# A change to a kernel

A Trainium2 kernel in raw Bass. Each change is traced through the code before it is run; then its result is given, and at the end why.

## The inputs

From the reference program:

~~~python
D_MODEL = 1024
BATCH = 1
SEQ = 1024
DEPTH = 1
MIX_WIDTH = D_MODEL
CONV_WIDTH = MIX_WIDTH // 2
CONV_GROUPS = 8
CONV_K = 3
RET_WIDTH = MIX_WIDTH - CONV_WIDTH
RET_HEADS = 4
RET_HEAD_DIM = RET_WIDTH // RET_HEADS
RET_CHUNK = 128
ROPE_BASE = 10000.0
D_FF = 4 * D_MODEL
NORM_EPS = 1e-6
IN_COLS = 3 * CONV_WIDTH + 4 * RET_WIDTH
DEPTH_2 = 2
N_MIXERS = 2
CONV_K_2 = 4
EPS = 1e-6
M_INNER = 2 * D_MODEL
M_HEADS = 4
M_DV = M_INNER // M_HEADS
M_DK = M_DV // 2
M_CHUNK = 64
R_WIDTH = 3 * D_MODEL // 2
R_BLOCKS = 8
R_BS = R_WIDTH // R_BLOCKS
LRU_C = 8.0
N_A = (DEPTH_2 + 1) // 2
N_B = DEPTH_2 // 2
_drawn_inputs = setup_inputs
def setup_inputs(seed=0):
    out = dict(first_inputs(seed))
    for name, value in second_inputs(seed + 1).items():
        if name != "x":
            out[name + "_2"] = value
    return out
def setup_inputs(seed=0):
    import zlib
    import numpy as np
    out = dict(_drawn_inputs(seed))
    spreads = {}
    factors = {'m_b_i_2': 64.0,
     'm_skip_2': 3.599,
     'r_b_a_2': 39.77,
     'r_b_x_2': 23.819,
     'm_norm_w_2': 3.074}
    for name, (base, spread) in spreads.items():
        noise = np.random.default_rng([zlib.crc32(name.encode()), seed]).standard_normal(out[name].shape)
        drawn = base * np.exp(spread * noise) if base else spread * noise
        out[name] = __import__('jax').numpy.asarray(drawn.astype(out[name].dtype))
    for name, factor in factors.items():
        out[name] = (out[name] * factor).astype(out[name].dtype)
    return out
~~~

## The kernel

This version passes the check below. Parts that the changes do not touch are left out, as marked.

~~~python
from contextlib import ExitStack
import concourse.bass as bass
from concourse import mybir
F32 = mybir.dt.float32
F32R = mybir.dt.float32r
ACT = mybir.ActivationFunctionType
ALU = mybir.AluOpType
ds = bass.ds
P = 128
D = 1024
S = 1024
KT = D // P
HALF = 512
# ... lines 14 to 16 left out
CHUNK = 128
CONSTS = 9 * 16
NCH = S // CHUNK
RET_COL = 1536
FF_BLOCKS = 8
M_HEADS = 4
M_INNER = 2048
MT = M_INNER // P
DV = 512
DK = 256
VT = DV // P
KK = DK // P
ROWS = M_HEADS * NCH
R_WIDTH = 1536
R_TILES = R_WIDTH // P
R_PAIRS = 4
# ... lines 33 to 54 left out
    at, out = 0, {}
# ... lines 56 to 59 left out
UNIT0, UNITS = first_of(2)
# ... lines 61 to 65 left out
def slot_uses(first, per, i, k):
    return first // 2 + (per // 2) * i + k // 2
VEC = [("n1g", KT), ("n2g", KT), ("n3g", KT), ("n4g", KT), ("n5g", KT), ("n6g", KT),
       ("cnw", 3 * CONV_TILES), ("cng", CONV_TILES), ("rng", RET_HEADS), ("zeta", RET_HEADS),
       ("chunk_decay", RET_HEADS), ("mcw", 4 * MT), ("mcb", MT), ("mnw", MT), ("msk", MT),
       ("rcw", 4 * R_TILES), ("rcb", R_TILES), ("rba", R_TILES), ("rbx", R_TILES),
       ("lam", R_TILES)]
VEC_AT = {}
VEC_N = 0
for _name, _n in VEC:
# ... lines 76 to 85 stand in the diff
def from1(n):
    return n + 1
def from16(n):
    return n + 16
def build(nc, d):
    ctx = ExitStack()
    with ctx:
        def dram(name, shape):
            return nc.dram_tensor(name, shape, F32, kind="Internal").ap()
        by_name = {}
# ... lines 96 to 106 left out
        o_kept = dram("o_kept", (MT, P, S))
        zn_kept = dram("zn_kept", (MT, P, S))
        zs_kept = dram("zs_kept", (MT, P, S))
# ... lines 110 to 130 left out
        raw = keep("w_raw", [P, 2, 1024])
        wh = keep("w_hi", [P, 2, 1024], F32R)
        wl = keep("w_lo", [P, 2, 1024], F32R)
        ident = keep("ident", [P, P])
        identr = keep("identr", [P, P], F32R)
        ones = keep("ones", [P, P])
        eps = keep("eps", [P, 1])
        zero = keep("zero", [P, 1])
        onesr = keep("onesr", [P, 4], F32R)
# ... lines 140 to 187 left out
        GXh = put("m_x_hi", [P, VT, S], F32R)
        GXl = put("m_x_lo", [P, VT, S], F32R)
        Vh = put("m_v_hi", [P, NCH, DV], F32R)
        Vl = put("m_v_lo", [P, NCH, DV], F32R)
        Mqh = put("m_q_hi", [P, KK, S], F32R)
        Mql = put("m_q_lo", [P, KK, S], F32R)
        Mkh = put("m_k_hi", [P, KK, S], F32R)
        Mkl = put("m_k_lo", [P, KK, S], F32R)
        Cf = put("m_c", [P, KK, 514])
        Ch = put("m_c_hi", [P, KK, 514], F32R)
        Cl = put("m_c_lo", [P, KK, 514], F32R)
        negmask = put("negmask", [P, P])
        cols = put("cols", [P, 5, ROWS])
        hc = put("head_cols", [P, 6, NCH])
        dlb = put("dlb", [P, ROWS])
        num = put("m_num", [P, DV])
        dcol = put("m_dcol", [P, 8])
        bst = put("m_bst", [P, 8])
        mst = put("m_mst", [P, 4])
        c_at = [U_AT - 2 * 4 * S, U_AT - 4 * S]
        Msh = place("m_s_hi", [P, S], F32R, at=c_at[0])[0]
        Msl = place("m_s_lo", [P, S], F32R, at=c_at[1])[0]
        ab_at = U_AT - 4 * 4 * S
        t1 = place("m_t1", [P, DV], F32, at=ab_at)[0]
        hh = place("m_hh", [P, DV], F32, at=ab_at + 2048)[0]
        yy = place("m_y", [P, DV], F32, at=ab_at + 4096)[0]
        och = put("m_och", [P, VT, CHUNK])
        znc = put("m_znc", [P, VT, CHUNK])
        zsc = put("m_zsc", [P, VT, CHUNK])
# ... lines 217 to 225 left out
        gone = put("gone", [ROWS, P])
# ... lines 227 to 237 left out
        PJ = ctx.enter_context(nc.psum_tensor("proj", [P, 2, 1024], F32))
        AX = ctx.enter_context(nc.psum_tensor("aux", [P, 2, 1024], F32))
        consts = sem("consts")
        consts_r = sem("consts_r")
        w_loaded = [sem("w_loaded0"), sem("w_loaded1")]
        w_rounded = sem("w_rounded")
        w_split = [sem("w_split0"), sem("w_split1")]
        w_used = [sem("w_used0"), sem("w_used1")]
# ... lines 246 to 260 left out
        g_ready = sem("g_ready")
        x_scaled = sem("x_scaled")
        def use(phase, i, k):
            return slot_uses(UNIT0[phase], UNITS_OF[phase], i, k)
# ... lines 265 to 268 left out
        NORMS = ["norm1", "norm2", "norm3", "norm4", "norm5", "norm6"]
        GAINS = dict(norm1="n1g", norm2="n2g", norm3="n3g", norm4="n4g", norm5="n5g", norm6="n6g")
        SOURCE = dict(norm1=("read", 0, 0), norm2=("conv_down", 0, 0), norm3=("ffn", FF_BLOCKS - 1, 4),
                      norm5=("mlstm", M_HEADS - 1, 8), norm6=("lru", R_PAIRS - 1, 12))
# ... lines 273 to 290 left out
        c = sems("c_pad c_0 c_1 c_2 c_y c_sq c_rstd c_n")
        f_sq = sem("f_sq")
        m = sems("m_pad m_c0 m_c1 m_c2 m_conv m_xc m_zn m_zs st_xm st_xc st_zn st_zs st_o "
# ... lines 294 to 302 left out
        def _(sp):
            for t in range(8):
                if t >= 2:
                    sp.wait_ge(pj_full[t % 2], t // 2)
                sp.dma_start((B, C)[t % 2][:, :], d["x"][t * P:(t + 1) * P, :]) \
                    .then_inc(xt_loaded[t % 2], 16)
            def load(phase, i, k, src, width):
                n = use(phase, i, k)
                sp.wait_ge(w_split[k % 2], from1(n))
                dst = raw[:, k % 2, :].rearrange("p (t n) -> p t n", n=width)[:, 0:src.shape[1], 0:src.shape[2]]
                sp.dma_start(dst, src).then_inc(w_loaded[k % 2], 16)
# ... lines 314 to 319 left out
            sp.wait_ge(x_spilled, 16)
            sp.wait_ge(g_ready, GREADY["ret"] + RET_HEADS)
            sp.dma_start(X[:, :, :], x_kept).then_inc(x_back, 16)
# ... lines 323 to 334 left out
            with sp.Fori(0, MT // 2) as i:
                for jj in range(2):
                    for k in range(3):
                        load("inner", i, jj * 3 + k, m_in[:, :, ds(i * 256 + (k * M_INNER + jj * P), P)], P)
            with sp.Fori(0, M_HEADS) as i:
                for k in range(2):
                    load("mlstm", i, k, m_v[:, ds(i * VT + 2 * k, 2), :], DV)
                for kept, q in ((xm_kept, 0), (xc_kept, 1)):
                    for t in range(VT):
                        u = 4 * q + t
                        if u >= 2:
                            sp.wait_ge(h["h_xsplit"], 8 * i + u - 1)
                        elif u == 0:
                            for s in ("st_xm", "st_xc", "st_zn", "st_zs", "st_o"):
                                sp.wait_ge(m[s], from16(16 * MT))
                            sp.wait_ge(h["h_done"], from1(NCH * i))
                        sp.dma_start((A, B)[t % 2][:, :], kept[ds(i * VT + t, 1), :, :].rearrange("a p s -> (a p) s")) \
                            .then_inc(h["h_x%d" % (t % 2)], 16)
                load("mlstm", i, 2, m_q[:, ds(i * VT, VT), :], DK)
# ... lines 354 to 365 stand in the diff
                for k in range(3):
                    load("lru", i, k, r_in[:, :, ds(i * 384 + k * P, P)], P)
                for k, w in ((3, d["gate_a"]), (4, d["gate_x"])):
                    load("lru", i, k, w[ds(i, 1), :, :].rearrange("a p (t n) -> (a p) t n", n=P), P)
                for k in range(3):
                    load("lru", i, 5 + k, r_in[:, :, ds(i * 384 + (R_WIDTH + k * P), P)], P)
                load_down("lru", i, 8, r_out, i * RT, RT)
            for t in range(8):
                sp.wait_ge(pj_free[t % 2], tile("write", 0, t) + 1)
                sp.dma_start(d["out"][t * P:(t + 1) * P, :], (B, C)[t % 2][:, :]).then_inc(out_stored[t % 2], 16)
            for s in out_stored:
                sp.wait_ge(s, 64)
        @block.gpsimd
# ... lines 379 to 393 stand in the diff
            mm = nc.tensor.matmul
            def mm3(out, lh, ll, rh, rl, start, stop, closes=None):
                first = mm(out, lh, rh, start=start, stop=False)
                if closes is not None:
                    first.then_inc(w_used[closes], 1)
                mm(out, lh, rl, start=False, stop=False)
                return mm(out, ll, rh, start=False, stop=stop)
            def start_unit(phase, i, k):
                pe.wait_ge(w_split[k % 2], from1(use(phase, i, k) + 1))
            def start_tile(phase, i, k):
# ... lines 404 to 406 left out
            def project(phase, i, k, p, xh, xl, kts, width, col, waits=None, closes=True):
                s = k % 2
                start_tile(phase, i, p)
                for kt in range(kts):
                    if waits is not None:
                        pe.wait_ge(*waits(kt))
                    at = kt * width + col
                    for j in range(2):
                        tok = slice(j * HALF, (j + 1) * HALF)
                        ins = mm3(PJ[:, p % 2, tok], wh[:, s, at:at + P], wl[:, s, at:at + P],
                                  xh[:, kt, tok], xl[:, kt, tok], kt == 0, kt == kts - 1,
                                  1 - s if closes and kt == 0 and j == 0 else None)
                ins.then_inc(pj_full[p % 2], 1)
            def up(phase, i, k, p, waits=None):
                start_unit(phase, i, k)
                project(phase, i, k, p, Uh, Ul, KT, P, 0, waits)
            def down(phase, i, k0, p0, gh, gl, kts, ready=None):
                for k in range(4):
                    start_unit(phase, i, k0 + k)
                    for j in range(2):
                        first = k == 0 and j == 0 and ready is not None
                        project(phase, i, k0 + k, p0 + 2 * k + j, gh, gl, kts, 256, j * P,
                                (lambda kt: (g_ready, ready + kt + 1)) if first else None, j == 0)
            def norm_sums(phase):
                first = 8 * NORMS.index(phase)
                for j in range(2):
                    start_aux(phase, 0, j)
                for t in range(KT):
                    pe.wait_ge(sq_ready, first + t + 1)
                    for j in range(2):
                        ins = mm(AX[:, j, 0:HALF], ones[:, :], (A, B)[t % 2][:, j * HALF:(j + 1) * HALF],
                                 start=t == 0, stop=t == KT - 1)
                        if t == KT - 1:
                            ins.then_inc(ax_full[j], 1)
                        elif j == 1:
                            ins.then_inc(sq_used, 1)
            u_wait = lambda phase: (lambda kt: (u_ready, UREADY[phase] + kt + 1))
            pe.wait_ge(consts, CONSTS)
            pe.wait_ge(consts_r, 4)
            for t in range(8):
                pe.wait_ge(xt_loaded[t % 2], 16 * (t // 2 + 1))
                start_tile("read", 0, t)
                for kt in range(KT):
                    ins = nc.tensor.transpose(PJ[:, t % 2, kt * P:(kt + 1) * P],
                                              (B, C)[t % 2][:, kt * P:(kt + 1) * P], ident[:, :])
# ... lines 452 to 530 left out
            mm(AX[:, 1, 0:ROWS], ones[0:ROWS, :], gdiag[:, :], start=True, stop=True).then_inc(ax_full[1], 1)
            with pe.Fori(0, M_HEADS) as i:
# ... lines 533 to 535 left out
                    start_tile("mlstm", i, p)
# ... lines 537 to 546 left out
                start_aux("mlstm", i, 0)
                pe.wait_ge(h["h_diag"], i + 1)
                for j in range(2):
                    tok = slice(j * HALF, (j + 1) * HALF)
                    mm(AX[:, 0, tok], ones[:, :], Dt[:, tok], start=True, stop=False).then_inc(w_used[j], 1)
                for j in range(2):
                    ins = mm(AX[:, 0, j * HALF:(j + 1) * HALF], ident[:, :],
                             negmask[:, :].unsqueeze(1).broadcast_to([P, 4, P]), start=False, stop=True)
                ins.then_inc(ax_full[0], 1)
                pe.wait_ge(h["h_xsplit"], 8 * i + 8)
                for k in range(2):
                    start_unit("mlstm", i, 2 + k)
                    for j in range(2):
                        project("mlstm", i, 2 + k, 4 + 2 * k + j, GXh, GXl, VT, DK, j * P,
                                closes=k == 1 and j == 0)
                start_aux("mlstm", i, 1)
                for kk in range(KK):
                    pe.wait_ge(pj_free[kk], tile("mlstm", i, 6 + kk) + 1)
                for n in range(NCH):
                    at = slice(n * P, (n + 1) * P)
                    for kk in range(KK):
                        ins = mm3(AX[:, 1, at], Mkh[:, kk, at], Mkl[:, kk, at], Mqh[:, kk, at], Mql[:, kk, at],
                                  kk == 0, kk == KK - 1)
                ins.then_inc(ax_full[1], 1)
                for kk in range(KK):
                    start_aux("mlstm", i, 2 + kk)
                    for n in range(NCH):
                        at = slice(n * P, (n + 1) * P)
                        mm(AX[:, kk, at], Mkh[:, kk, at], identr[:, :], start=True, stop=False)
                        ins = mm(AX[:, kk, at], Mkl[:, kk, at], identr[:, :], start=False, stop=True)
                    ins.then_inc(ax_full[kk], 1)
                for s in range(2):
                    pe.wait_ge(pj_free[s], tile("mlstm", i, 6 + s) + 1)
# ... lines 580 to 623 stand in the diff
            with pe.Fori(0, R_PAIRS) as i:
                for k in range(3):
                    up("lru", i, k, k, u_wait("norm5") if k == 0 else None)
                pe.wait_ge(l["l_xclo"], from1(3 * i + 3))
                for k in range(2):
                    s = (3 + k) % 2
                    start_unit("lru", i, 3 + k)
                    for t in range(RT):
                        qs = [q for q, (_, b) in enumerate(GATE_TILES) if b == t]
                        p = 3 + 3 * k + t
                        start_tile("lru", i, p)
                        for q in qs:
                            for j in range(2):
                                tok = slice(j * HALF, (j + 1) * HALF)
                                ins = mm3(PJ[:, p % 2, tok], wh[:, s, q * P:(q + 1) * P],
                                          wl[:, s, q * P:(q + 1) * P], XCh[:, GATE_TILES[q][0], tok],
# ... lines 640 to 644 left out
                down("lru", i, 8, 12, G3h, G3l, RT, GREADY["lru"] + 3 * i)
# ... lines 646 to 654 left out
        def _(act):
            raise_starts(act, "act")
            def fn(out, in_, func, scale=1.0, bias=0.0):
                return nc.scalar.activation(out, in_, func, bias=bias, scale=scale)
            def norm(phase):
                first = 8 * NORMS.index(phase)
# ... lines 661 to 673 left out
                for j in range(2):
                    at = slice(j * HALF, (j + 1) * HALF)
                    act.wait_ge(ax_full[j], aux(phase, 0, j) + 1)
                    fn(C[:, at], AX[:, j, 0:HALF], ACT.Ln, 1.0 / D, eps[:, 0:1]).then_inc(ax_free[j], 1)
                    act.wait_ge(ax_free[j], aux(phase, 0, j) + 1)
                    fn(Dt[:, at], C[:, at], ACT.Exp, -0.5).then_inc(rstd_ready, 1)
                if phase in UREADY:
                    for t in range(KT):
                        act.wait_ge(y_ready, UREADY[phase] + t + 1)
                        fn(Uh[:, t, :], (A, B)[t % 2][:, :], ACT.Copy).then_inc(u_rounded, 1)
            for dst, name in ((ident, "ident"), (ones, "ones"), (group64, "group64"), (vec, "vec"),
                              (mbif, "mbif"), (cos, "cos"), (sin, "sin"), (decay, "decay"), (xi, "xi")):
                act.dma_start(dst[tuple(slice(None) for _ in dst.shape)], d[name]).then_inc(consts, 16)
# ... lines 687 to 774 left out
            with act.Fori(0, MT // 2) as i:
                for jj in range(2):
# ... lines 777 to 795 left out
                    act.wait_ge(m["m_zn"], from1(2 * i + jj))
                    fn(H[:, :], PJ[:, s, :], ACT.Silu).then_inc(pj_free[s], 1)
# ... lines 798 to 800 left out
                    fn(O[:, :], PJ[:, s, :], ACT.Sigmoid).then_inc(pj_free[s], 1)
# ... lines 802 to 804 left out
                    act.wait_ge(m["m_zs"], from1(2 * i + (jj + 1)))
                    act.dma_start(zs_kept[ds(j, 1), :, :].rearrange("a p s -> (a p) s"), Q[:, :]) \
                        .then_inc(m["st_zs"], 16)
                    act.wait_ge(m["m_zn"], from1(2 * i + (jj + 1)))
# ... lines 809 to 811 left out
            for s in range(2):
                act.wait_ge(pj_full[s], tile("mlstm", 0, 0))
            act.dma_start(gi[:, :], gate_kept[0].rearrange("h (c t) -> (h c) t", t=CHUNK)).then_inc(m["g_back"], 16)
            act.dma_start(gf[:, :], gate_kept[1].rearrange("h (c t) -> (h c) t", t=CHUNK)).then_inc(m["g_back"], 16)
# ... lines 816 to 832 left out
            act.dma_start(last_kept[2].rearrange("(h c) -> h c", c=NCH), sc4[:, 2, 0:NCH]).then_inc(m["ga_mback"], 16)
# ... lines 834 to 840 left out
            fn(cols[:, :, :].rearrange("p q r -> p (q r)"), AX[:, 0, 0:5 * ROWS], ACT.Copy).then_inc(ax_free[0], 1)
            act.wait_ge(ax_full[1], aux("gate", 0, 1) + 1)
            fn(dlb[:, :], AX[:, 1, 0:ROWS], ACT.Copy).then_inc(ax_free[1], 1)
            with act.Fori(0, M_HEADS) as i:
                def stage(u):
                    act.wait_ge(h["h_x%d" % (u % 2)], 64 * i + 16 * (u // 2 + 1))
                    fn(GXh[:, u % 4, :], (A, B)[u % 2][:, :], ACT.Copy).then_inc(h["h_xround"], 1)
                act.wait_ge(pj_full[1], tile("mlstm", i, 0))
                for u in range(4):
                    stage(u)
                for p in range(4):
                    act.wait_ge(pj_full[p % 2], tile("mlstm", i, p) + 1)
                    fn(Vh[:, 2 * p:2 * p + 2, :].rearrange("p a s -> p (a s)"), PJ[:, p % 2, :], ACT.Copy) \
# ... lines 854 to 856 left out
                for kk in range(KK):
                    act.wait_ge(pj_full[kk], tile("mlstm", i, 4 + kk) + 1)
                    fn(Mqh[:, kk, :], PJ[:, kk, :], ACT.Copy, DK ** -0.5).then_inc(h["h_qhi"], 1)
                for kk in range(KK):
                    act.wait_ge(pj_full[kk], tile("mlstm", i, 6 + kk) + 1)
                    fn(Mkh[:, kk, :], PJ[:, kk, :], ACT.Copy).then_inc(h["h_khi"], 1)
                act.wait_ge(ax_free[0], aux("mlstm", i, 0) + 1)
                fn(Dt[:, :], Dt[:, :], ACT.Exp).then_inc(h["h_w"], 1)
                act.wait_ge(ax_free[1], aux("mlstm", i, 1) + 1)
                fn(Msh[:, :], B[:, :], ACT.Copy).then_inc(h["h_smhi"], 1)
# ... lines 867 to 887 stand in the diff
                    s = t % 2
                    act.wait_ge(pj_full[s], tile("lru", i, t) + 1)
                    act.wait_ge(l["l_xc"], from1(3 * i + t))
                    if t == 0:
                        act.wait_ge(g_ready, 3 * i + GREADY["lru"])
                    fn(A[:, :], PJ[:, s, :], ACT.Copy).then_inc(pj_free[s], 1)
                    act.wait_ge(l["l_xc"], from1(3 * i + (t + 1)))
                    fn(XCh[:, t, :], B[:, :], ACT.Copy).then_inc(l["l_xchi"], 1)
                for t in range(RT):
                    s = (3 + t) % 2
                    act.wait_ge(pj_full[s], tile("lru", i, 3 + t) + 1)
                    fn(R3[:, t, :], PJ[:, s, :], ACT.Sigmoid, 1.0, v("rba", 3 * i + t)).then_inc(pj_free[s], 1)
                for t in range(RT):
# ... lines 901 to 903 left out
                    fn(B[:, :], PJ[:, s, :], ACT.Sigmoid, 1.0, v("rbx", 3 * i + t)).then_inc(pj_free[s], 1)
# ... lines 905 to 908 left out
                    fn(Dt[:, :], R3[:, t, :], ACT.Sqrt, -1.0).then_inc(l["l_sqrt"], 1)
                act.wait_ge(pj_full[1], tile("lru", i, 0))
                for t in range(RT):
# ... lines 912 to 914 left out
                    act.wait_ge(g_ready, 3 * i + (GREADY["lru"] + t))
                    fn(A[:, :], PJ[:, s, :], ACT.Silu).then_inc(pj_free[s], 1)
                    act.wait_ge(l["l_y"], 3 * i + (t + 1))
                    fn(G3h[:, t, :], A[:, :], ACT.Copy).then_inc(g_rounded, 1)
            norm("norm6")
        @block.vector
        def _(dve):
            raise_starts(dve, "dve")
            V = nc.vector
            def tt(out, a, b, op=ALU.mult):
                return V.tensor_tensor(out, a, b, op)
            def stt(out, a, s, b, op0=ALU.mult, op1=ALU.add):
                return V.scalar_tensor_tensor(out=out, in0=a, scalar=s, in1=b, op0=op0, op1=op1)
            def lo(out, whole, hi):
                return V.tensor_tensor(out, whole, hi.bitcast(F32), ALU.subtract)
            def norm(phase):
                dve.wait_ge(rstd_ready, 2 * NORMS.index(phase) + 2)
                g = GAINS[phase]
                if phase not in UREADY:
                    for t in range(KT):
                        stt(X[:, t, :], X[:, t, :], v(g, t), Dt[:, :], ALU.mult, ALU.mult).then_inc(x_scaled, 1)
                    return
                for t in range(KT + 1):
# ... lines 938 to 942 left out
                    if t >= 1:
                        dve.wait_ge(u_rounded, UREADY[phase] + t)
                        lo(Ul[:, t - 1, :], (A, B)[(t - 1) % 2][:, :], Uh[:, t - 1, :]).then_inc(u_ready, 1)
            def add_down(phase, i, p0):
                for t in range(KT):
                    s = (p0 + t) % 2
                    dve.wait_ge(pj_full[s], tile(phase, i, p0 + t) + 1)
                    tt(X[:, t, :], PJ[:, s, :], X[:, t, :], ALU.add).then_inc(pj_free[s], 1)
            V.memset(eps[:, :], EPS).then_inc(consts_r, 1)
            V.memset(zero[:, :], 0.0).then_inc(consts_r, 1)
            dve.wait_ge(consts, CONSTS)
            V.tensor_copy(identr[:, :], ident[:, :]).then_inc(consts_r, 1)
            V.tensor_copy(onesr[:, :], ones[:, 0:4]).then_inc(consts_r, 1)
# ... lines 956 to 1077 left out
            def step(ins):
# ... lines 1079 to 1104 left out
            V.tensor_copy(gcol[:, 0:1], gF[:, CHUNK - 1:CHUNK]).then_inc(m["ga_last"], 1)
            V.tensor_copy(gcol[:, 1:2], gA[:, CHUNK - 1:CHUNK]).then_inc(m["ga_last"], 1)
            dve.wait_ge(m["ga_lastback"], 48)
            V.memset(sc4[:, 2, 0:1], 0.0).then_inc(m["ga_m"], 1)
            V.tensor_tensor_scan(sc4[:, 2, 1:NCH + 1], sc4[:, 1, 0:NCH], sc4[:, 0, 0:NCH], 0.0,
                                 ALU.max, ALU.add).then_inc(m["ga_m"], 1)
# ... lines 1111 to 1113 left out
            V.tensor_scalar(gcol[:, 3:4], gM[:, CHUNK - 1:CHUNK], -1.0, None, ALU.mult).then_inc(m["ga_rows"], 1)
            V.tensor_scalar(g5[:, 1, :], gM[:, :], -1.0, None, ALU.mult).then_inc(m["ga_rows"], 1)
# ... lines 1116 to 1120 left out
            with dve.Fori(0, M_HEADS) as i:
                V.tensor_copy(hc[:, 0:5, :], cols[:, :, ds(NCH * i, NCH)])
                V.tensor_copy(hc[:, 5, :], dlb[:, ds(NCH * i, NCH)]).then_inc(h["h_hc"], 1)
                dve.wait_ge(h["h_hc"], i + 1)
                tt(by_chunk(Dt), ident[:, :].unsqueeze(1).broadcast_to([P, NCH, P]),
                   hc[:, 1, :].unsqueeze(2).broadcast_to([P, NCH, P])).then_inc(h["h_diag"], 1)
                def stage(u):
                    dve.wait_ge(h["h_xround"], 8 * i + (u + 1))
                    lo(GXl[:, u % 4, :], (A, B)[u % 2][:, :], GXh[:, u % 4, :]).then_inc(h["h_xsplit"], 1)
                for u in range(4):
                    stage(u)
                for p in range(4):
                    dve.wait_ge(h["h_vhi"], 4 * i + (p + 1))
                    lo(Vl[:, 2 * p:2 * p + 2, :].rearrange("p a s -> p (a s)"), PJ[:, p % 2, :],
                       Vh[:, 2 * p:2 * p + 2, :].rearrange("p a s -> p (a s)")).then_inc(pj_free[p % 2], 1)
                dve.wait_ge(ax_full[0], aux("mlstm", i, 0) + 1)
                tt(by_chunk(Dt), by_chunk(AX[:, 0, :]), hc[:, 0, :].unsqueeze(2).broadcast_to([P, NCH, P]),
                   ALU.add).then_inc(ax_free[0], 1)
                for u in range(4, 8):
                    stage(u)
                for kk in range(KK):
                    dve.wait_ge(h["h_qhi"], 2 * i + (kk + 1))
                    stt(Mql[:, kk, :], PJ[:, kk, :], DK ** -0.5, Mqh[:, kk, :].bitcast(F32), ALU.mult,
                        ALU.subtract).then_inc(pj_free[kk], 1)
                for kk in range(KK):
                    dve.wait_ge(h["h_khi"], 2 * i + (kk + 1))
                    lo(Mkl[:, kk, :], PJ[:, kk, :], Mkh[:, kk, :]).then_inc(pj_free[kk], 1)
                dve.wait_ge(h["h_w"], i + 1)
                dve.wait_ge(ax_full[1], aux("mlstm", i, 1) + 1)
                tt(B[:, :], AX[:, 1, :], Dt[:, :]).then_inc(ax_free[1], 1)
                dve.wait_ge(h["h_smhi"], i + 1)
                lo(Msl[:, :], B[:, :], Msh[:, :]).then_inc(h["h_smlo"], 1)
                dve.wait_ge(h["h_smlo"], i + 1)
                for kk in range(KK):
                    dve.wait_ge(ax_full[kk], aux("mlstm", i, 2 + kk) + 1)
                    tt(by_chunk((A, B)[kk]), by_chunk(AX[:, kk, :]),
                       hc[:, 4, :].unsqueeze(2).broadcast_to([P, NCH, P])).then_inc(ax_free[kk], 1)
                for kk in range(KK):
# ... lines 1159 to 1216 stand in the diff
            dve.wait_ge(l["l_pad"], 1)
            with dve.Fori(0, R_PAIRS) as i:
                for t in range(RT):
                    j = 3 * i + t
                    dve.wait_ge(pj_free[t % 2], tile("lru", i, t) + 1)
                    dve.wait_ge(l["l_xclo"], from1(3 * i + t))
                    V.tensor_scalar(B[:, :], Ap[:, 5:5 + S], v("rcw", j), v("rcb", j), ALU.mult, ALU.add) \
                        .then_inc(l["l_c0"], 1)
                    dve.wait_ge(l["l_c0"], 3 * i + (t + 1))
                    stt(B[:, :], Ap[:, 6:6 + S], v("rcw", R_TILES + j), B[:, :]).then_inc(l["l_c1"], 1)
                    dve.wait_ge(l["l_c1"], 3 * i + (t + 1))
                    stt(B[:, :], Ap[:, 7:7 + S], v("rcw", 2 * R_TILES + j), B[:, :]).then_inc(l["l_c2"], 1)
                    dve.wait_ge(l["l_c2"], 3 * i + (t + 1))
                    stt(B[:, :], Ap[:, 8:8 + S], v("rcw", 3 * R_TILES + j), B[:, :]).then_inc(l["l_xc"], 1)
                    dve.wait_ge(l["l_xchi"], 3 * i + (t + 1))
                    lo(XCl[:, t, :], B[:, :], XCh[:, t, :]).then_inc(l["l_xclo"], 1)
# ... lines 1233 to 1237 left out
                for t in range(RT):
                    dve.wait_ge(l["l_ix"], from1(3 * i + t))
                    tt(A[:, :], XCh[:, t, :].bitcast(F32), XCl[:, t, :].bitcast(F32), ALU.add).then_inc(l["l_x"], 1)
                    dve.wait_ge(l["l_x"], 3 * i + (t + 1))
                    dve.wait_ge(pj_free[(6 + t) % 2], tile("lru", i, 6 + t) + 1)
                    tt(B[:, :], B[:, :], A[:, :]).then_inc(l["l_ix"], 1)
                    dve.wait_ge(l["l_th"], 3 * i + (t + 1))
                    tt(R3[:, t, :], C[:, :], C[:, :]).then_inc(l["l_aa"], 1)
                    dve.wait_ge(l["l_aa"], 3 * i + (t + 1))
                    stt(R3[:, t, :], R3[:, t, :], 1.0, Dt[:, :], ALU.add, ALU.mult).then_inc(l["l_e"], 1)
                    dve.wait_ge(l["l_sqrt"], 3 * i + (t + 1))
                    dve.wait_ge(l["l_ix"], from1(3 * i + (t + 1)))
                    tt(B[:, :], B[:, :], Dt[:, :]).then_inc(l["l_bt"], 1)
# ... lines 1251 to 1253 left out
                for t in range(RT):
                    dve.wait_ge(pj_free[(9 + t) % 2], tile("lru", i, 9 + t) + 1)
                    dve.wait_ge(l["l_h"], from1(3 * i + (t + 1)))
                    tt(A[:, :], A[:, :], R3[:, t, :]).then_inc(l["l_y"], 1)
                    dve.wait_ge(g_rounded, 3 * i + (GREADY["lru"] + t + 1))
                    lo(G3l[:, t, :], A[:, :], G3h[:, t, :]).then_inc(g_ready, 1)
                add_down("lru", i, 12)
            norm("norm6")
            for t in range(8):
# ... lines 1263 to 1266 left out
                V.tensor_copy(T[:, :], PJ[:, t % 2, :]).then_inc(pj_free[t % 2], 1)
def kernel(**inputs):
# ... lines 1269 to 1334 left out
    got = run_bass_kernel_spmd(nc, [feeds], core_ids=[0])
    return np.asarray(got.results[0]["out"]).reshape(1, S, D)
~~~

## The check

Each version is built for the chip and then run in the instruction-level simulator with its race detector on. The run must end, and the outputs must be finite and agree with the reference within bounds. A version can fail by a data race, a semaphore race, a deadlock, NaN or inf, wrong values, a read of memory that it has not written, or a refusal by the build. The simulator fills memory that was never written with NaN and refuses most reads of bytes that still belong to an earlier tile. The race detector takes semaphore waits and drains, with what follows from them, as order. Queue order serves between TensorE's matmuls and transposes, except in the row-tile case below; on another engine it does not order a compute instruction's write after an earlier compute instruction's read, whatever the distance. It also counts as data races, when nothing orders them, two engines on one PSUM bank and 32-partition quadrant, reads included; two matmuls from different row tiles of one tiling mode into one bank and quadrant; and two Pool instructions in which different Q7 cores both read or both write the same 16 partitions, the cores being counted from each operand's start partition. A wait on an engine's compute instruction covers its earlier compute instructions. Most reads of SBUF or PSUM bytes last written under another tensor's name are refused, padding included.

## Change 1, to the kernel above

~~~diff
--- before.py
+++ after.py
@@ -76,10 +76,10 @@
     VEC_AT[_name] = VEC_N
     VEC_N += _n
 START1 = {
-    "pool": ["w_split0", "w_split1"],
-    "pe": ["w_used0", "h_qc", "h_hnT"],
+    "pool": ["w_split0", "w_split1", "h_y", "h_done"],
+    "pe": ["w_used0", "h_qc", "h_oT", "h_hnT"],
     "act": ["g_rounded", "h_t1", "h_yhi", "m_xc"],
-    "dve": ["g_ready", "c_y", "c_n", "m_conv", "m_zs", "m_zn", "h_done", "h_hh", "h_y1", "h_y", "h_den",
+    "dve": ["g_ready", "c_y", "c_n", "m_conv", "m_zs", "m_zn", "h_hh", "h_y1", "h_den",
             "h_num", "l_xc", "l_h", "l_ix", "l_xclo"],
 }
 START16 = {"act": ["st_xm", "st_xc", "st_zn", "st_zs", "st_o"]}
@@ -354,12 +354,16 @@
                 load("mlstm", i, 3, m_k[:, ds(i * VT, VT), :], DK)
                 for k in range(2):
                     load("mlstm", i, 4 + k, m_out[:, ds(i * VT, VT), k * 256:(k + 1) * 256], 256)
-                for n in range(NCH):
-                    for kept, dst, got, gone in ((o_kept, och, "h_och", "h_hh"), (zn_kept, znc, "h_znc", "h_y1"),
-                                                 (zs_kept, zsc, "h_zsc", "h_y")):
-                        sp.wait_ge(h[gone], from1(NCH * i + n))
-                        sp.dma_start(dst[:, :, :], kept[ds(i * VT, VT), :, n * CHUNK:(n + 1) * CHUNK]
-                                     .rearrange("t p s -> p t s")).then_inc(h[got], 16)
+                def stage_chunk(kept, dst, got, gone, n):
+                    sp.wait_ge(h[gone], from1(NCH * i + n))
+                    sp.dma_start(dst[:, :, :], kept[ds(i * VT, VT), :, n * CHUNK:(n + 1) * CHUNK]
+                                 .rearrange("t p s -> p t s")).then_inc(h[got], 16)
+                for n in range(NCH + 1):
+                    if n < NCH:
+                        stage_chunk(o_kept, och, "h_och", "h_oT", n)
+                    if n >= 1:
+                        stage_chunk(zn_kept, znc, "h_znc", "h_y1", n - 1)
+                        stage_chunk(zs_kept, zsc, "h_zsc", "h_y", n - 1)
                 for k in range(2, 4):
                     load("mlstm", i, 4 + k, m_out[:, ds(i * VT, VT), k * 256:(k + 1) * 256], 256)
             with sp.Fori(0, R_PAIRS) as i:
@@ -379,15 +383,36 @@
         def _(pool):
             raise_starts(pool, "pool")
             pool.wait_ge(consts_r, 4)
-            with pool.Fori(0, UNITS // 2) as i:
+            def split_unit(s, n):
+                pool.wait_ge(w_loaded[s], 16 * n + 16)
+                pool.wait_ge(w_used[s], n + 1)
+                nc.gpsimd.tensor_tensor(wh[:, s, :], raw[:, s, :], zero[:, 0:1].broadcast_to([P, 1024]),
+                                        ALU.add).then_inc(w_rounded, 1)
+                pool.wait_ge(w_rounded, 2 * n + (s + 1))
+                nc.gpsimd.tensor_tensor(wl[:, s, :], raw[:, s, :], wh[:, s, :].bitcast(F32),
+                                        ALU.subtract).then_inc(w_split[s], 1)
+            with pool.Fori(0, UNIT0["mlstm"] // 2) as i:
                 for s in range(2):
-                    pool.wait_ge(w_loaded[s], 16 * i + 16)
-                    pool.wait_ge(w_used[s], i + 1)
-                    nc.gpsimd.tensor_tensor(wh[:, s, :], raw[:, s, :], zero[:, 0:1].broadcast_to([P, 1024]),
-                                            ALU.add).then_inc(w_rounded, 1)
-                    pool.wait_ge(w_rounded, 2 * i + (s + 1))
-                    nc.gpsimd.tensor_tensor(wl[:, s, :], raw[:, s, :], wh[:, s, :].bitcast(F32),
-                                            ALU.subtract).then_inc(w_split[s], 1)
+                    split_unit(s, i)
+            with pool.Fori(0, M_HEADS) as i:
+                for k in range(6):
+                    split_unit(k % 2, use("mlstm", i, k))
+                for n in range(NCH):
+                    g = NCH * i + n
+                    pool.wait_ge(h["h_y1"], from1(g + 1))
+                    pool.wait_ge(h["h_zsc"], 16 * g + 16)
+                    nc.gpsimd.tensor_tensor(yy[:, :], yy[:, :], zsc[:, :, :].rearrange("p t s -> p (t s)"),
+                                            ALU.add).then_inc(h["h_y"], 1)
+                    pool.wait_ge(h["h_yhi"], from1(g + 1))
+                    nc.gpsimd.tensor_tensor(GXl[:, :, n * P:(n + 1) * P],
+                                            yy[:, :].rearrange("p (t s) -> p t s", t=VT),
+                                            GXh[:, :, n * P:(n + 1) * P].bitcast(F32),
+                                            ALU.subtract).then_inc(h["h_done"], 1)
+                for k in range(6, 8):
+                    split_unit(k % 2, use("mlstm", i, k))
+            with pool.Fori(0, (UNITS - UNIT0["norm5"]) // 2) as i:
+                for s in range(2):
+                    split_unit(s, i + UNIT0["norm5"] // 2)
         @block.tensor
         def _(pe):
             raise_starts(pe, "pe")
@@ -580,44 +605,49 @@
                     pe.wait_ge(ax_free[s], aux("mlstm", i, 2 + s) + 1)
                 pe.wait_ge(h["h_smlo"], i + 1)
                 pe.wait_ge(h["h_ktlo"], 2 * i + 2)
-                for n in range(NCH):
-                    g = NCH * i + n
-                    at = slice(n * P, (n + 1) * P)
-                    pe.wait_ge(h["h_clo"], g + 1)
-                    pe.wait_ge(h["h_t1"], from1(g))
-                    pe.wait_ge(h["h_den"], from1(g))
-                    for kk in range(KK):
-                        mm3(PJ[:, 0, 0:DV], Mqh[:, kk, at], Mql[:, kk, at], Ch[:, kk, 0:DV], Cl[:, kk, 0:DV],
-                            kk == 0, kk == KK - 1)
-                    for kk in range(KK):
-                        mm3(AX[:, 1, 0:2], Mqh[:, kk, at], Mql[:, kk, at], Ch[:, kk, DV:DV + 2],
-                            Cl[:, kk, DV:DV + 2], kk == 0, kk == KK - 1)
-                    mm(AX[:, 1, 2:4], Msh[:, at], onesr[:, 0:2], start=True, stop=False)
-                    mm(AX[:, 1, 2:4], Msl[:, at], onesr[:, 0:2], start=False, stop=True).then_inc(h["h_qc"], 1)
-                    pe.wait_ge(h["h_num"], from1(g))
-                    mm3(PJ[:, 0, DV:2 * DV], Msh[:, at], Msl[:, at], Vh[:, n, :], Vl[:, n, :], True, True) \
-                        .then_inc(h["h_sv"], 1)
-                    if n < NCH - 1:
-                        pe.wait_ge(h["h_c"], g + 1)
+                for step in range(NCH + 1):
+                    if step < NCH:
+                        n = step
+                        g = NCH * i + n
+                        at = slice(n * P, (n + 1) * P)
+                        if n < NCH - 1:
+                            pe.wait_ge(h["h_c"], g + 1)
+                            for kk in range(KK):
+                                mm3(AX[:, 0, kk * DV:(kk + 1) * DV], Mkh[:, kk, at], Mkl[:, kk, at],
+                                    Vh[:, n, :], Vl[:, n, :], True, True)
+                            for kk in range(KK):
+                                add = AX[:, 1, HALF + 2 * kk:HALF + 2 * kk + 2]
+                                mm(add, Mkh[:, kk, at], onesr[:, 0:2], start=True, stop=False)
+                                ins = mm(add, Mkl[:, kk, at], onesr[:, 0:2], start=False, stop=True)
+                            ins.then_inc(h["h_cu"], 1)
+                        pe.wait_ge(h["h_och"], 16 * (g + 1))
+                        pe.wait_ge(h["h_hh"], from1(g))
+                        for t in range(VT):
+                            ins = nc.tensor.transpose(PJ[:, 1, t * P:(t + 1) * P], och[:, t, :], ident[:, :])
+                        ins.then_inc(h["h_oT"], 1)
+                        pe.wait_ge(h["h_num"], from1(g))
+                        mm3(PJ[:, 0, DV:2 * DV], Msh[:, at], Msl[:, at], Vh[:, n, :], Vl[:, n, :], True, True) \
+                            .then_inc(h["h_sv"], 1)
+                        pe.wait_ge(h["h_clo"], g + 1)
+                        pe.wait_ge(h["h_t1"], from1(g))
+                        pe.wait_ge(h["h_den"], from1(g))
                         for kk in range(KK):
-                            mm3(AX[:, 0, kk * DV:(kk + 1) * DV], Mkh[:, kk, at], Mkl[:, kk, at],
-                                Vh[:, n, :], Vl[:, n, :], True, True)
+                            mm3(PJ[:, 0, 0:DV], Mqh[:, kk, at], Mql[:, kk, at], Ch[:, kk, 0:DV],
+                                Cl[:, kk, 0:DV], kk == 0, kk == KK - 1)
                         for kk in range(KK):
-                            add = AX[:, 1, HALF + 2 * kk:HALF + 2 * kk + 2]
-                            mm(add, Mkh[:, kk, at], onesr[:, 0:2], start=True, stop=False)
-                            ins = mm(add, Mkl[:, kk, at], onesr[:, 0:2], start=False, stop=True)
-                        ins.then_inc(h["h_cu"], 1)
-                    pe.wait_ge(h["h_och"], 16 * (g + 1))
-                    pe.wait_ge(h["h_hh"], from1(g))
-                    for t in range(VT):
-                        ins = nc.tensor.transpose(PJ[:, 1, t * P:(t + 1) * P], och[:, t, :], ident[:, :])
-                    ins.then_inc(h["h_oT"], 1)
-                    pe.wait_ge(h["h_hn"], g + 1)
-                    pe.wait_ge(h["h_y1"], from1(g))
-                    for t in range(VT):
-                        ins = nc.tensor.transpose(PJ[:, 1, HALF + t * P:HALF + (t + 1) * P],
-                                                  hh[:, t * P:(t + 1) * P], ident[:, :])
-                    ins.then_inc(h["h_hnT"], 1)
+                            mm3(AX[:, 1, 0:2], Mqh[:, kk, at], Mql[:, kk, at], Ch[:, kk, DV:DV + 2],
+                                Cl[:, kk, DV:DV + 2], kk == 0, kk == KK - 1)
+                        mm(AX[:, 1, 2:4], Msh[:, at], onesr[:, 0:2], start=True, stop=False)
+                        mm(AX[:, 1, 2:4], Msl[:, at], onesr[:, 0:2], start=False, stop=True) \
+                            .then_inc(h["h_qc"], 1)
+                    if step >= 1:
+                        g = NCH * i + (step - 1)
+                        pe.wait_ge(h["h_hn"], g + 1)
+                        pe.wait_ge(h["h_y1"], from1(g))
+                        for t in range(VT):
+                            ins = nc.tensor.transpose(PJ[:, 1, HALF + t * P:HALF + (t + 1) * P],
+                                                      hh[:, t * P:(t + 1) * P], ident[:, :])
+                        ins.then_inc(h["h_hnT"], 1)
                 pe.wait_ge(h["h_done"], from1(NCH * i + NCH))
                 down("mlstm", i, 4, 8, GXh, GXl, VT)
             norm_sums("norm5")
@@ -867,21 +897,26 @@
                 for kk in range(KK):
                     act.wait_ge(ax_free[kk], aux("mlstm", i, 2 + kk) + 1)
                     fn(Mkh[:, kk, :], (A, B)[kk][:, :], ACT.Copy).then_inc(h["h_kthi"], 1)
-                for n in range(NCH):
-                    g = NCH * i + n
-                    act.wait_ge(h["h_c"], g + 1)
-                    act.wait_ge(h["h_qc"], from1(g))
-                    fn(Ch[:, :, :], Cf[:, :, :], ACT.Copy).then_inc(h["h_chi"], 1)
-                    act.wait_ge(h["h_qc"], from1(g + 1))
-                    act.wait_ge(h["h_num"], from1(g))
-                    if n == 0:
-                        act.wait_ge(h["h_ktlo"], 2 * i + 2)
-                    fn(t1[:, :], PJ[:, 0, 0:DV], ACT.Copy, hc[:, 2, n:n + 1]).then_inc(h["h_t1"], 1)
-                    act.wait_ge(h["h_st2"], g + 1)
-                    fn(mst[:, 2:3], mst[:, 1:2], ACT.Sqrt, 1.0, eps[:, 0:1]).then_inc(h["h_std"], 1)
-                    act.wait_ge(h["h_y"], from1(g + 1))
-                    fn(GXh[:, :, n * P:(n + 1) * P], yy[:, :].rearrange("p (t s) -> p t s", t=VT), ACT.Copy) \
-                        .then_inc(h["h_yhi"], 1)
+                for step in range(NCH + 2):
+                    if step < NCH:
+                        g = NCH * i + step
+                        act.wait_ge(h["h_c"], g + 1)
+                        act.wait_ge(h["h_qc"], from1(g))
+                        fn(Ch[:, :, :], Cf[:, :, :], ACT.Copy).then_inc(h["h_chi"], 1)
+                    if 1 <= step <= NCH:
+                        act.wait_ge(h["h_st2"], NCH * i + step)
+                        fn(mst[:, 2:3], mst[:, 1:2], ACT.Sqrt, 1.0, eps[:, 0:1]).then_inc(h["h_std"], 1)
+                    if step < NCH:
+                        act.wait_ge(h["h_qc"], from1(g + 1))
+                        act.wait_ge(h["h_num"], from1(g))
+                        if step == 0:
+                            act.wait_ge(h["h_ktlo"], 2 * i + 2)
+                        fn(t1[:, :], PJ[:, 0, 0:DV], ACT.Copy, hc[:, 2, step:step + 1]).then_inc(h["h_t1"], 1)
+                    if step >= 2:
+                        n = step - 2
+                        act.wait_ge(h["h_y"], from1(NCH * i + (n + 1)))
+                        fn(GXh[:, :, n * P:(n + 1) * P], yy[:, :].rearrange("p (t s) -> p t s", t=VT),
+                           ACT.Copy).then_inc(h["h_yhi"], 1)
             norm("norm5")
             with act.Fori(0, R_PAIRS) as i:
                 for t in range(RT):
@@ -1159,58 +1194,60 @@
                     dve.wait_ge(h["h_kthi"], 2 * i + (kk + 1))
                     lo(Mkl[:, kk, :], (A, B)[kk][:, :], Mkh[:, kk, :]).then_inc(h["h_ktlo"], 1)
                 V.memset(Cf[:, :, :], 0.0).then_inc(h["h_c"], 1)
-                for n in range(NCH):
-                    g = NCH * i + n
-                    dve.wait_ge(h["h_chi"], g + 1)
-                    dve.wait_ge(h["h_c"], g + 1)
-                    lo(Cl[:, :, :], Cf[:, :, :], Ch[:, :, :]).then_inc(h["h_clo"], 1)
-                    dve.wait_ge(h["h_qc"], from1(g + 1))
-                    V.tensor_scalar(dcol[:, 0:1], AX[:, 1, 0:1], hc[:, 2, n:n + 1], AX[:, 1, 2:3], ALU.mult,
-                                    ALU.add).then_inc(h["h_den"], 1)
-                    dve.wait_ge(h["h_den"], from1(g + 1))
-                    V.tensor_scalar(dcol[:, 3:4], dcol[:, 0:1], -1.0, hc[:, 3, n:n + 1], ALU.mult,
-                                    ALU.max).then_inc(h["h_d0"], 1)
-                    dve.wait_ge(h["h_d0"], g + 1)
-                    tt(dcol[:, 1:2], dcol[:, 0:1], dcol[:, 3:4], ALU.max).then_inc(h["h_d1"], 1)
-                    dve.wait_ge(h["h_d1"], g + 1)
-                    V.reciprocal(dcol[:, 2:3], dcol[:, 1:2]).then_inc(h["h_d2"], 1)
-                    dve.wait_ge(h["h_t1"], from1(g + 1))
-                    dve.wait_ge(h["h_sv"], g + 1)
-                    tt(num[:, :], PJ[:, 0, DV:2 * DV], t1[:, :], ALU.add).then_inc(h["h_num"], 1)
-                    if n < NCH - 1:
-                        dve.wait_ge(h["h_cu"], 7 * i + (n + 1))
-                        for kk in range(KK):
-                            stt(Cf[:, kk, 0:DV], Cf[:, kk, 0:DV], hc[:, 5, n:n + 1],
-                                AX[:, 0, kk * DV:(kk + 1) * DV])
+                for step in range(NCH + 2):
+                    if 1 <= step < NCH:
+                        n = step - 1
+                        dve.wait_ge(h["h_cu"], 7 * i + step)
+                        dve.wait_ge(h["h_clo"], NCH * i + step)
+                        stt(Cf[:, :, 0:DV], Cf[:, :, 0:DV], hc[:, 5, n:n + 1],
+                            AX[:, 0, :].rearrange("p (k a) -> p k a", k=KK))
                         stt(Cf[:, :, DV:DV + 2], Cf[:, :, DV:DV + 2], hc[:, 5, n:n + 1],
                             AX[:, 1, HALF:HALF + 4].rearrange("p (k a) -> p k a", k=KK)).then_inc(h["h_c"], 1)
-                    dve.wait_ge(h["h_oT"], g + 1)
-                    dve.wait_ge(h["h_num"], from1(g + 1))
-                    dve.wait_ge(h["h_d2"], g + 1)
-                    dve.wait_ge(h["h_hnT"], from1(g))
-                    stt(hh[:, :], num[:, :], dcol[:, 2:3], PJ[:, 1, 0:DV], ALU.mult, ALU.mult).then_inc(h["h_hh"], 1)
-                    dve.wait_ge(h["h_hh"], from1(g + 1))
-                    V.bn_stats(bst[:, 0:6], hh[:, :]).then_inc(h["h_st"], 1)
-                    dve.wait_ge(h["h_st"], g + 1)
-                    V.memset(dcol[:, 7:8], 0.0)
-                    V.bn_aggr(mst[:, 0:2], bst[:, 0:6]).then_inc(h["h_st2"], 1)
-                    dve.wait_ge(h["h_std"], g + 1)
-                    V.reciprocal(mst[:, 3:4], mst[:, 2:3]).then_inc(h["h_rs"], 1)
-                    dve.wait_ge(h["h_rs"], g + 1)
-                    V.tensor_scalar(hh[:, :], hh[:, :], mst[:, 0:1], mst[:, 3:4], ALU.subtract, ALU.mult) \
-                        .then_inc(h["h_hn"], 1)
-                    dve.wait_ge(h["h_hnT"], from1(g + 1))
-                    dve.wait_ge(h["h_znc"], 16 * g + 16)
-                    dve.wait_ge(h["h_yhi"], from1(g))
-                    tt(yy[:, :], PJ[:, 1, DV:2 * DV], znc[:, :, :].rearrange("p t s -> p (t s)")) \
-                        .then_inc(h["h_y1"], 1)
-                    dve.wait_ge(h["h_y1"], from1(g + 1))
-                    dve.wait_ge(h["h_zsc"], 16 * g + 16)
-                    tt(yy[:, :], yy[:, :], zsc[:, :, :].rearrange("p t s -> p (t s)"), ALU.add) \
-                        .then_inc(h["h_y"], 1)
-                    dve.wait_ge(h["h_yhi"], from1(g + 1))
-                    lo(GXl[:, :, n * P:(n + 1) * P], yy[:, :].rearrange("p (t s) -> p t s", t=VT),
-                       GXh[:, :, n * P:(n + 1) * P]).then_inc(h["h_done"], 1)
+                    if 1 <= step <= NCH:
+                        n = step - 1
+                        g = NCH * i + n
+                        dve.wait_ge(h["h_qc"], from1(g + 1))
+                        V.tensor_scalar(dcol[:, 0:1], AX[:, 1, 0:1], hc[:, 2, n:n + 1], AX[:, 1, 2:3], ALU.mult,
+                                        ALU.add).then_inc(h["h_den"], 1)
+                        dve.wait_ge(h["h_den"], from1(g + 1))
+                        V.tensor_scalar(dcol[:, 3:4], dcol[:, 0:1], -1.0, hc[:, 3, n:n + 1], ALU.mult,
+                                        ALU.max).then_inc(h["h_d0"], 1)
+                        dve.wait_ge(h["h_t1"], from1(g + 1))
+                        dve.wait_ge(h["h_sv"], g + 1)
+                        tt(num[:, :], PJ[:, 0, DV:2 * DV], t1[:, :], ALU.add).then_inc(h["h_num"], 1)
+                        dve.wait_ge(h["h_d0"], g + 1)
+                        tt(dcol[:, 1:2], dcol[:, 0:1], dcol[:, 3:4], ALU.max).then_inc(h["h_d1"], 1)
+                        dve.wait_ge(h["h_d1"], g + 1)
+                        V.reciprocal(dcol[:, 2:3], dcol[:, 1:2]).then_inc(h["h_d2"], 1)
+                        dve.wait_ge(h["h_oT"], from1(g + 1))
+                        dve.wait_ge(h["h_num"], from1(g + 1))
+                        dve.wait_ge(h["h_d2"], g + 1)
+                        dve.wait_ge(h["h_hnT"], from1(g))
+                        stt(hh[:, :], num[:, :], dcol[:, 2:3], PJ[:, 1, 0:DV], ALU.mult, ALU.mult) \
+                            .then_inc(h["h_hh"], 1)
+                        dve.wait_ge(h["h_hh"], from1(g + 1))
+                        V.bn_stats(bst[:, 0:6], hh[:, :]).then_inc(h["h_st"], 1)
+                        dve.wait_ge(h["h_st"], g + 1)
+                        V.memset(dcol[:, 7:8], 0.0)
+                        V.bn_aggr(mst[:, 0:2], bst[:, 0:6]).then_inc(h["h_st2"], 1)
+                    if step < NCH:
+                        g = NCH * i + step
+                        dve.wait_ge(h["h_chi"], g + 1)
+                        lo(Cl[:, :, :], Cf[:, :, :], Ch[:, :, :]).then_inc(h["h_clo"], 1)
+                    if step >= 2:
+                        g = NCH * i + (step - 2)
+                        dve.wait_ge(h["h_hnT"], from1(g + 1))
+                        dve.wait_ge(h["h_znc"], 16 * g + 16)
+                        dve.wait_ge(h["h_done"], from1(g))
+                        tt(yy[:, :], PJ[:, 1, DV:2 * DV], znc[:, :, :].rearrange("p t s -> p (t s)")) \
+                            .then_inc(h["h_y1"], 1)
+                    if 1 <= step <= NCH:
+                        g = NCH * i + (step - 1)
+                        dve.wait_ge(h["h_std"], g + 1)
+                        V.reciprocal(mst[:, 3:4], mst[:, 2:3]).then_inc(h["h_rs"], 1)
+                        dve.wait_ge(h["h_rs"], g + 1)
+                        V.tensor_scalar(hh[:, :], hh[:, :], mst[:, 0:1], mst[:, 3:4], ALU.subtract, ALU.mult) \
+                            .then_inc(h["h_hn"], 1)
                 add_down("mlstm", i, 8)
             norm("norm5")
             V.memset(Ap[:, 0:8], 0.0).then_inc(l["l_pad"], 1)
~~~

### Trace

1. The diff, in order.
 - `START1`: `h_y` and `h_done` move from dve to pool; `h_oT` is added to pe.
 - SP: `och` loads run one chunk ahead and are gated by `h_oT` instead of `h_hh`; `znc` and `zsc` loads trail by one chunk.
 - Pool: one loop over `UNITS // 2` becomes three parts. The middle part, per head, splits units 0 to 5, then does 8 chunks of `yy += zsc` and `GXl`, then splits units 6 and 7.
 - PE: chunk order becomes state update, `oT`, `sv`, `qc`; `hnT` trails one step.
 - ACT: `Ch`, `Sqrt` of the previous chunk, `t1`, then `GXh` two steps late.
 - DVE: a skewed schedule; the two `Cf` updates over kk merge into one; `yy + zsc` and `lo(GXl...)` leave.

2. Raised semaphores. `h_oT` is waited by SP as `from1(NCH*i+n)`: for g=0 that is 1, given by the start raise. DVE now waits `from1(g + 1)`, which is 2 after the first `oT`. `h_y` for zsc at g=0 needs 1, and `h_done` in DVE's `from1(g)` needs 1; both are raised on pool, their new incrementing engine. PE's `from1(NCH*i + NCH)` for head 0 is 9: the raise plus 8 chunks. Counts agree.

3. State path. Can `Cf` be updated while ACT or DVE still reads it? The update at step 1 waits `h_clo` >= 8i+1. That increment follows `lo(Cl, Cf, Ch)`, which follows `h_chi`, ACT's read. Step 7 waits `h_cu` >= 7i+7, and PE gives 7 per head (n=0..6). The dropped `h_c` wait before `lo(Cl...)` is implied, because ACT waited `h_c` before incrementing `h_chi`. `Ch` for chunk n+1 waits `h_qc` from1(g), so PE has finished reading the old `Ch` and `Cl`. Closed by those waits.

4. PSUM in the chunk loop. AX row 0 (two banks) and AX[:,1,512:516] are written for chunk 1 only after `h_c` >= 8i+2, which DVE gives after reading both. AX[:,1,0:4] sits in another bank and is rewritten only after `h_den` from1(g). PJ[:,0,0:512] waits `h_t1`, PJ[:,0,512:] waits `h_num`, PJ[:,1,0:512] waits `h_hh`, PJ[:,1,512:] waits `h_y1`. The merged `Cf` update has one PSUM tensor input, with shape [128, 2, 512] on both sides, which is legal on VectorE. No bank has two engines at once.

5. DVE scratch. `hh` for chunk n+1 waits `h_hnT` from1(g), so PE has read the old one. That wait also covers the earlier `tensor_scalar` reading `mst`, since PE waited `h_hn` first. `bst` is protected through `h_st2`, ACT's `h_std` and DVE's wait on it. Closed.

6. Pool operands. `yy`, `zsc`, `GXh` and `GXl` are SBUF, so the rule in the Trainium skill's "PSUM — Partial Sum Buffer" that GpSimd cannot touch PSUM is kept. `yy` is read after `h_y1`; DVE rewrites it only after `h_done` from1(g), which follows Pool's last read.

7. Pool order is now a dependency. Previously Pool only split weights, so being parked on a unit stopped nothing in the chunk loop. Can `for k in range(6)` always finish before chunk 0? Each `split_unit` has `pool.wait_ge(w_used[s], n + 1)`.
 Let b be the use number of unit 1 in head i (slot 1). Unit 1 needs `w_used[1]` >= b+1, unit 3 needs b+2, unit 5 needs b+3, unit 7 needs b+4. `w_used1` has no start raise; `w_used0` has one.

8. Who increments `w_used[1]` within a head? Printed:
 - the `ones` x `Dt` matmuls, `.then_inc(w_used[j], 1)` for j=0,1: one on slot 1, before units 2 and 3 are used;
 - units 2 and 3: `closes=k == 1 and j == 0`, so only unit 3 increments, and it increments `w_used[1 - s]` with s=1, that is `w_used[0]`;
 - `down("mlstm", i, 4, ...)`: unit 4 increments slot 1, unit 5 slot 0, unit 6 slot 1, unit 7 slot 0.
 That makes three on slot 1. Lines 537 to 546, the V projection, are left out. Four uses of slot 1 per head need four increments, so exactly one must be there; a different number would drift over four heads in the passing kernel.

9. Could a surplus let unit 5 through earlier? Unit 5's split overwrites `wh[:, 1, :]` and `wl[:, 1, :]`, which hold unit 3's k weights. After PE starts unit 3, the printed lines up to `down` (scores, k transposes, the chunk loop) contain no increment of `w_used[1]`. If b+3 had been reached before that, the passing kernel would have overwritten unit 3's weights without order. So the value is b+2 (V's one, then the diagonal's) and b+3 comes only from the first matmul of unit 4.

10. Where does PE issue unit 4? After `pe.wait_ge(h["h_done"], from1(NCH * i + NCH))`, then `down`. For head 0 `h_done` must be 9. Its increments are now all Pool's, in the chunk loop that stands after `split_unit(1, use("mlstm", 0, 5))`.
 Unit 4 itself passes on Pool: slot 0 was closed by unit 3's first matmul. Unit 5 loads too, since SP only waits `w_split[1]` for unit 3. Pool then stops at `w_used[1]` >= b+3.

11. Following the rest in head 0: DVE reaches step 2 and makes `h_y1` = 2 (with its raise), having needed only `h_done` >= 1. Pool does not reach `h_y`. ACT stops at step 2 on `h_y` >= from1(1) = 2. DVE's next y1 needs `h_done` >= 2. PE cannot go beyond the chunk loop. The cycle is Pool on `w_used[1]`, PE on `h_done`, `h_done` on Pool. It does not depend on timing.

12. Remaining places. SP's units 6 and 7 load after the chunks and wait on splits 4 and 5; split 5 never comes. The third Pool loop uses `UNIT0["norm5"]`, whose definition is left out; nothing printed speaks against it. The first Pool loop ends at unit index `UNIT0["mlstm"]`, consistent with `use`.

13. Forecast: no race was found in the skewed chunk loop, and the operands are legal. The split of unit 5 placed ahead of the chunk work closes a cycle certain on every schedule, in the first mLSTM head. The run should hang.

Verdict before the run: it deadlocks (chance of passing: 3 in 100).

### Result

The version deadlocked.

~~~text
DeadlockException: Deadlock detected!
simulate(): machine quiescent with 8 timeline(s) still parked — deadlock:
  Core 0: SP waits for PL, PL waits for PE, PE waits for SP.
  The program has branches, so an instruction said to be still to come may never run.
  Core 0: SP is stuck at I-501 (DMACopy, kernel.py:359): h_y (Sem226) is 1 and must be >= 2. PL I-798 (TensorTensor, kernel.py:404) would add 1, but comes 5 instructions after I-783, where PL is stuck; 7 more instructions would add to it.
  Core 0: PL is stuck at I-783 (TensorTensor, kernel.py:389): w_used1 (Sem108) is 77 and must be >= 78. PE I-3161 (Matmult, kernel.py:421) adds 1 on each pass of its loop, and PE is stuck in that loop at I-3637; 9 more instructions would add to it.
  Core 0: PE is stuck at I-3637 (EventSemaphore, just before kernel.py:626): h_och (Sem206) is 48 and must be >= 64. SP I-485 (DMACopy, kernel.py:359) adds 16 on each pass of its loop, and SP is stuck in that loop at I-501; 7 more instructions would add to it.
  Core 0: DVE is stuck at I-6665 (TensorTensor, kernel.py:964): h_chi (Sem203) is 3 and must be >= 4. ACT I-5418 (Activation, kernel.py:688) adds 1 on each pass of its loop, and ACT is stuck in that loop at I-5448; 7 more instructions would add to it.
  Core 0: ACT is stuck at I-5448 (Activation, kernel.py:688): h_y (Sem226) is 1 and must be >= 2. PL I-798 (TensorTensor, kernel.py:404) would add 1, but comes 5 instructions after I-783, where PL is stuck; 7 m
~~~

## Trying a fix

Steps 7 to 11 found it: Pool's unit 5 split needs `w_used1` 78, has 77. PE stops at `h_och` 48 of 64, SP and ACT at `h_y` 1 of 2, DVE at `h_chi`. Unit 5 must be split after Pool's chunk work; unit 4 stays before it.

~~~diff
--- before.py
+++ after.py
@@ -396,5 +396,5 @@
                     split_unit(s, i)
             with pool.Fori(0, M_HEADS) as i:
-                for k in range(6):
+                for k in range(5):
                     split_unit(k % 2, use("mlstm", i, k))
                 for n in range(NCH):
@@ -409,5 +409,5 @@
                                             GXh[:, :, n * P:(n + 1) * P].bitcast(F32),
                                             ALU.subtract).then_inc(h["h_done"], 1)
-                for k in range(6, 8):
+                for k in range(5, 8):
                     split_unit(k % 2, use("mlstm", i, k))
             with pool.Fori(0, (UNITS - UNIT0["norm5"]) // 2) as i:
~~~

Pool now reaches `h_y` and `h_done` without needing `down`; PE then starts unit 4, already split, and its first matmul releases unit 5. Unit order and all counts stay the same, and SP loads unit 5 before the chunks. The skewed chunk loop, recounted to its last step, shows no cycle or race. The main risk is a fault first exposed beyond head 0, or one resting on left-out lines such as `UNIT0`. Chance of passing: 88 in 100.

The patched version passed the check.

The pass confirms that Pool's chunk work no longer waits on unit 4's first matmul, and that no second fault lay behind the hang under this check; the patched version was not run on a chip. The patch cures the fault and adds no wait. It gives up no overlap: with b+3 on `w_used[1]` coming only from unit 4's first matmul, unit 5's split could not run before `down`. The forecast's doubt about left-out lines such as `UNIT0` did not come true, and the printed lines show no other place to mend.

## Why change 1 failed

The deciding rule is the code's waits together with in-order queues: an engine parked on a wait holds back everything queued behind it, including the work that would lead to the increment it waits for. Before the change DVE did the `yy` add and the `GXl` subtraction, and Pool only split weights, so a parked Pool held back nothing in the chunk loop. A chip would hang too, since nothing else supplies the increment (not run there).

The trace in hindsight. The forecast was right, and steps 7 to 10 decided it: Pool needs `w_used[1]` at b+3, which only unit 4 gives; the message's 78 makes b 75. Step 11 names PE's wait too late in "PE on `h_done`": PE stops earlier, at `h_och`, because SP is held by `h_y` at chunk 1's `zsc`. The printed cycle is SP, Pool, PE, SP; the `h_done` cycle lies behind it. DVE likewise stops at `h_chi`, before the `h_done` >= 2 wait that step 11 mentions. ACT's stop on `h_y` >= 2 is confirmed. Steps 8 and 9 inferred the V projection's increment from left-out lines; the value 77 fits but does not print it.

To carry over. When work moves onto an engine that already waits to recycle buffers, find for each wait queued ahead of it the exact instruction that increments the semaphore, and check that this instruction does not stand behind the moved work's results.
